# A change to a kernel

A Trainium2 kernel in raw Bass. Each change is traced through the code before it is run; then its result is given, and at the end why.

## The inputs

From the reference program:

~~~python
D_MODEL = 1024
BATCH = 1
SEQ = 1024
DEPTH = 2
DEC_BATCH = 8
DEC_SEQ = 8
PAST_LEN = 1024
PAGE_SIZE = 128
HEAD_DIM = 64
N_EVEN = (DEPTH + 1) // 2
N_ODD = DEPTH // 2
NSA_HEADS = 8
NSA_KV = 2
NSA_REP = NSA_HEADS // NSA_KV
CMP_STRIDE = 16
CMP_BLOCK = 2 * CMP_STRIDE
CMP_HIDDEN = 2 * HEAD_DIM
SEL_BLOCK = 64
N_SELECT = 16
WINDOW = 512
Q_BLOCK = 128
ROPE_DIM = HEAD_DIM // 4
ROPE_THETA = 500000.0
RWKV_HEADS = 8
RWKV_WIDTH = RWKV_HEADS * HEAD_DIM
LORA_W = 64
LORA_A = 64
LORA_G = 128
RWKV_GN_EPS = 64e-5
GLA_HEADS = 4
GLA_DK = D_MODEL // 2 // GLA_HEADS
GLA_DV = D_MODEL // GLA_HEADS
GLA_RANK = 16
GLA_TAU = 16.0
GLA_CHUNK = 64
D_FF = ((8 * D_MODEL // 3 + 255) // 256) * 256
NSA_Q = NSA_HEADS * HEAD_DIM
NSA_KVW = 3 * 2 * NSA_KV * HEAD_DIM
NSA_IN = NSA_Q + NSA_KVW + 3 * NSA_HEADS
RWKV_IN = 3 * RWKV_WIDTH + LORA_W + LORA_A + LORA_G
EVEN_IN = NSA_IN + RWKV_IN
MIX_WIDTH = NSA_Q + RWKV_WIDTH
GLA_KW = GLA_HEADS * GLA_DK
GLA_VW = GLA_HEADS * GLA_DV
~~~

The reference program's inputs, by name, type and shape:

~~~text
x_prompt: float32 [1, 1024, 1024]
x_sample: float32 [8, 8, 1024]
cache_nsa_kv: float32 [1, 80, 128, 4, 2, 64]
cache_nsa_win: float32 [1, 8, 512, 2, 2, 64]
state_rwkv: float32 [1, 8, 8, 64, 64]
state_rwkv_shift: float32 [1, 8, 1792]
state_gla: float32 [1, 8, 4, 128, 256]
page_table: int32 [8, 8]
norm_mix: float32 [2, 1024]
norm_ffn: float32 [2, 1024]
w_in_even: float32 [1, 1024, 3096]
nsa_qnorm: float32 [1, 64]
nsa_knorm: float32 [1, 3, 64]
cmp_w1: float32 [1, 2, 32, 64, 128]
cmp_w2: float32 [1, 2, 128, 64]
cmp_pe: float32 [1, 2, 32, 64]
rwkv_mu: float32 [1, 1792]
rwkv_w0: float32 [1, 512]
rwkv_wB: float32 [1, 64, 512]
rwkv_a0: float32 [1, 512]
rwkv_aB: float32 [1, 64, 512]
rwkv_gB: float32 [1, 128, 512]
rwkv_kk: float32 [1, 512]
rwkv_ka: float32 [1, 512]
rwkv_rk: float32 [1, 8, 64]
rwkv_ln_w: float32 [1, 512]
rwkv_ln_b: float32 [1, 512]
w_out_even: float32 [1, 1024, 1024]
w_in_odd: float32 [1, 1024, 3088]
gla_gate_up: float32 [1, 16, 512]
gla_gate_b: float32 [1, 512]
gla_norm: float32 [1, 256]
w_out_odd: float32 [1, 1024, 1024]
ffn_gate: float32 [2, 1024, 2816]
ffn_up: float32 [2, 1024, 2816]
ffn_down: float32 [2, 2816, 1024]
~~~

## The kernel

This version passes the check below. Parts that the changes do not touch are left out, as marked.

~~~python
from contextlib import ExitStack
import numpy as np
import concourse.bass as bass
from concourse import mybir
F32 = mybir.dt.float32
F32R = mybir.dt.float32r
I32 = mybir.dt.int32
BF16 = mybir.dt.bfloat16
ALU = mybir.AluOpType
ACT = mybir.ActivationFunctionType
AX = mybir.AxisListType.X
ds = bass.ds
P = 128
D = 1024
KT = D // P
NP = 1024
NB, SS = 8, 8
NS = NB * SS
TOK = NP + NS
HD = 64
FF = 2816
FT = FF // P
PARTS = ((0, 5), (5, 5), (10, 4), (14, 4), (18, 4))
CH = ((0, 384), (384, 384), (768, 320))
NCMP = 63
NSEL = 17
NEG = -1e30
KSETS = 3
QK = 512 + KSETS * P
NSAW = QK + KSETS * P + 24
RT = 14
EPS = 1e-6
GN_EPS = 64e-5
def _constants():
    i = np.arange(P)
    t64, c64 = i[:, None] % 64, np.arange(64)[None, :]
    same8 = (t64 // 8) == (c64 // 8)
    parts = {
        "ident": np.eye(P),
        "ones": np.ones((P, P)),
        "upto": (c64 >= t64) * 1.0,
        "upto8": (c64 >= t64) * same8 * 1.0,
        "bcol": np.broadcast_to((np.arange(8)[:, None] == c64[0][None, :] // 8) * 1.0, (P, 8, 64)),
        "brow": (t64 // 8 == np.arange(8)[None, :]) * 1.0,
        "scan": np.broadcast_to(np.where(np.arange(TOK) < NP, np.arange(TOK) % 64, np.arange(TOK) % 8)[None, :] != 0, (P, TOK)) * 1.0,
        "blk": (i[:, None] // 64 == i[None, :] // 64) * 1.0,
        "causal": np.where(i[None, :] <= i[:, None], 0.0, NEG),
        "window": np.where(i[None, :] > i[:, None], 0.0, NEG),
        "cmpmask": np.where(16 * np.arange(NCMP)[None, None, :] + 31 <= (i[:, None] + 128 * np.arange(8)[None, :])[:, :, None], 0.0, NEG),
        "seen": (i[:, None] >= 31) * 1.0,
        "id2": (t64 == c64) * 1.0,
        "below": (c64 < t64) * 1.0,
        "above": (c64 > t64) * 1.0,
        "below8": (c64 < t64) * same8 * 1.0,
        "above8": (c64 > t64) * same8 * 1.0,
        "smask": np.where(np.arange(8)[None, :] <= i[:, None] % 8, 0.0, NEG),
        "swmask": np.where(np.arange(8)[None, :] > i[:, None] % 8, 0.0, NEG),
        "selmap": ((16 * i[:, None] <= 64 * np.arange(NSEL)[None, :] + 63) & (16 * i[:, None] + 31 >= 64 * np.arange(NSEL)[None, :]) & (i[:, None] < NCMP)) * 1.0,
        "samerow": ((i[:, None] // 32 == i[None, :] // 32) & (i[:, None] % 8 == i[None, :] % 8)) * 1.0,
        "blkid": np.broadcast_to(np.arange(NSEL)[None, :] * 1.0, (P, NSEL)),
    }
    half = 8
    inv = (np.float32(500000.0) ** (-np.arange(half, dtype=np.float32) / np.float32(half))).astype(np.float32)
    pos = np.concatenate([np.arange(NP), 1024 + np.arange(NS) % SS, np.zeros(64)]).astype(np.float32)
    ang = pos[:, None] * inv[None, :]
    rope = np.concatenate([np.cos(ang), np.sin(ang)], axis=1).reshape(9, P, 16).transpose(1, 0, 2)
    parts["rope"] = rope
    return {k: np.ascontiguousarray(v, dtype=np.float32) for k, v in parts.items()}
GLA_CONST = ("ident", "ones", "upto", "upto8", "bcol", "brow", "scan")
PARAMS = (("mix", 16), ("ffn", 16), ("mu", 14), ("w0", 4), ("a0", 4), ("kk", 4), ("ka", 4), ("rk", 4),
# ... lines 71 to 76 stand in the diff
        self.waited = {}
    def mark(self, instruction):
        instruction.then_inc(self.sem, 1)
    def next(self, engine, n=1):
        who = str(engine.engine)
        self.waited[who] = self.waited.get(who, 0) + n
        engine.wait_ge(self.sem, self.waited[who])
def signals(nc, ctx, prefix, listed):
    return names(**{n: Signal(nc, ctx, prefix + n) for n in listed.split()})
def allocate(nc, ctx):
    sb = lambda name, shape: ctx.enter_context(nc.sbuf_tensor(name, shape, F32))
    sem = lambda n: ctx.enter_context(nc.semaphore(n))
    param = sb("param", [P, sum(n for _, n in PARAMS)])
    col, at = {}, 0
    for name, n in PARAMS:
        col[name] = param[:, at:at + n]
        at += n
    with ExitStack() as whole:
        resid = whole.enter_context(nc.sbuf_tensor("resid", [P, KT, TOK], F32))
    low = ctx.enter_context(nc.sbuf_tensor("resid_low", [P, KT, TOK], F32R))
    g = names(nc=nc, param=param, col=col, resid=resid, resid_low=low, mean=sb("mean", [P, P]))
    g.next_sum = g.next_square = None
    g.norm_signals = signals(nc, ctx, "norm_", "squares squared mean_ready root_ready rounded lowered summed next_squared next_summed normed")
    g.split_signals = signals(nc, ctx, "split_", "high both early")
    g.const_here, g.tokens_moved = sem("const_here"), sem("tokens_moved")
    g.window_copied, g.resid_stored, g.resid_back = sem("window_copied"), sem("resid_stored"), sem("resid_back")
    g.acts_here = [sem(f"acts_here{i}") for i in range(KT)]
    g.x_here, g.param_here = [sem(f"x_here{c}") for c in range(3)], sem("param_here")
    g.ff_sems = names(**{n: sem("ff_" + n) for n in (
        "gate_here", "up_here", "down_here0", "down_here1", "gate_hi", "up_hi", "down_hi", "gate_lo", "up_lo", "down_lo",
        "gate_done", "up_done", "down_done", "silu_done", "gate_out", "up_out", "down_out", "hid_ready")})
    g.out_sems = names(**{n: sem("wo_" + n) for n in ("here0", "here1", "hi", "lo", "done", "out")})
    g.ps = ctx.enter_context(nc.psum_tensor("ps", [P, 8, 512], F32))
    return g
def allocate_mixer(g, ctx, shapes):
    sb = lambda name, shape: ctx.enter_context(g.nc.sbuf_tensor(name, shape, F32))
    layer = g.layer
    const = sb(f"const{layer}", [P, sum(int(np.prod(s[1:])) for s in shapes.values())])
    items, at = {}, 0
    for name, s in shapes.items():
        n = int(np.prod(s[1:]))
        v = const[:, at:at + n]
        items[name] = v.rearrange("p (a b) -> p a b", b=s[2]) if len(s) == 3 else v
        at += n
    with ExitStack() as whole:
        act = whole.enter_context(g.nc.sbuf_tensor(f"act{layer}", [P, KT, TOK], F32))
    act_high = None
    if layer == 0:
        ctx.enter_context(g.nc.sbuf_tensor("act_place", [P, KT, TOK], F32))
    else:
        act_high = ctx.enter_context(g.nc.sbuf_tensor("act_high", [P, KT, TOK], F32R))
    m = names(nc=g.nc, next_sum=g.next_sum, next_square=g.next_square, const=const, tokens_moved=g.tokens_moved, resid_low=g.resid_low, resid_stored=g.resid_stored, resid_back=g.resid_back, spilled=g.spilled, col=g.col, resid=g.resid, mean=g.mean, ps=g.ps, norm_signals=g.norm_signals,
              const_here=g.const_here, acts_here=g.acts_here, x_here=g.x_here, param_here=g.param_here, layer=layer, act=act, act_high=act_high, shapes=shapes, **items)
    return m
def load_inputs(g, d):
    nc = g.nc
    with nc.Block() as block:
        @block.sync
        def _(sp):
            for c, (o, n) in enumerate(CH):
                sp.dma_start(g.resid[:, :, o:o + n], d.x[:, :, o:o + n]).then_inc(g.x_here[c], 16)
                if c == 0:
                    sp.dma_start(g.param[:, :], d.param).then_inc(g.param_here, 16)
        @block.gpsimd
        def _(pool):
            pool.memset(g.mean[:, :], 1.0 / D)
def products(pe, g, bank, hi, lo, k, xh, xl, first, last):
    passes = ((hi, xh), (lo, xh), (hi, xl))
    for i, (w, x) in enumerate(passes):
        for c, (o, n) in enumerate(CH):
            mm = pe.matmul(g.ps[:, bank + c, 0:n], w[:, k, :], x[:, o:o + n],
# ... lines 148 to 474 left out
def nsa_project(g, d, rw, c):
# ... lines 476 to 482 left out
    with ExitStack() as ctx:
# ... lines 484 to 494 left out
        product, squared, summed, root, scaled = sem("product"), sem("squared"), sem("summed"), sem("root"), sem("scaled")
# ... lines 496 to 529 left out
        def _(pe):
            def project(t, R):
                b = 3 * (t % 2)
                if t >= 2:
                    pe.wait_ge(scaled, t - 1)
# ... lines 535 to 554 left out
            def turn(t, R):
# ... lines 556 to 558 left out
                for j in range(7):
                    mm = pe.transpose(g.ps[:, 6 + j // 4, (j % 4) * P:(j % 4) * P + R], qk[t % 2][0:R, j * P:j * P + P],
                                      g.ident[0:R, 0:R])
# ... lines 562 to 571 left out
        def _(act):
# ... lines 573 to 580 left out
            for t, R in tiles:
# ... lines 582 to 590 left out
                if t >= 1:
                    act.wait_ge(scaled, t)
# ... lines 593 to 600 left out
        def _(dve):
# ... lines 602 to 623 left out
            for t, R in tiles:
# ... lines 625 to 641 left out
                dve.tensor_tensor(v, v, rn[0:R, 0, :].unsqueeze(2).to_broadcast([R, H, HD]), ALU.mult).then_inc(scaled, 1)
# ... lines 643 to 677 left out
def nsa_compress(g, d, c):
    nc = g.nc
    with ExitStack() as ctx:
# ... lines 681 to 709 left out
        def _(pe):
# ... lines 711 to 718 left out
            def hidden(s):
# ... lines 720 to 728 left out
                if s == 0:
                    pe.wait_ge(rows_here, 16 * 16)
                    for x in range(4):
                        for i in range(4):
                            mm = pe.transpose(g.ps[:, 4 + x, i * P:(i + 1) * P], rows[:, i, x, :], g.ident)
# ... lines 734 to 841 left out
def nsa_prompt(g, d):
# ... lines 843 to 848 left out
        return len(keys(t, part)) + part
    steps = [(y, a, min(4, 2 * size(y) - a)) for y in range(len(pairs)) for a in range(0, 2 * size(y), 4)]
    of_pair = [[x for x, s in enumerate(steps) if s[0] == y] for y in range(len(pairs))]
    with ExitStack() as ctx:
        sem = lambda s: ctx.enter_context(nc.semaphore("na_" + s))
        sb = lambda s, shape, dt=F32: ctx.enter_context(nc.sbuf_tensor("na_" + s, shape, dt))
        idle = g.resid[:, :, :].rearrange("p a n -> p (a n)")
        prob = [idle[:, 0:2048].rearrange("p (a n) -> p a n", n=1024), idle[:, 2048:3584].rearrange("p (a n) -> p a n", n=768)]
        probT = [idle[:, 3584:5632].rearrange("p (s n) -> p s n", n=P), idle[:, 5632:7168].rearrange("p (s n) -> p s n", n=P)]
        top = sb("top", [P, 4, 2])
        total = sb("total", [P, 4, 2])
        weight = sb("weight", [P, 4, 2])
        masks = sb("masks", [P, 3, P], BF16)
        cmpmask = sb("cmpmask", [P, 8, NCMP], BF16)
        scored, maxed, expd, scaled = sem("scored"), sem("maxed"), sem("expd"), sem("scaled")
        turned, moved = sem("turned"), sem("moved")
        masks_ready, blank, summed, stored = sem("masks_ready"), sem("blank"), sem("summed"), sem("stored")
        block = ctx.enter_context(nc.Block())
        ident, causal, window = (masks[:, x, :] for x in range(3))
        @block.sync
        def _(sp):
            sp.dma_start(g.pt[:, :], d.pages).then_inc(g.pt_here, 16)
            sp.wait_ge(g.pt_here, 16)
            for b in range(4):
                load_past(g, d, sp, b)
            sp.dma_start(g.newv[:, :, 0:2 * P], d.kv[NP:TOK, 512:768].rearrange("(b q) c -> q b c", q=SS)).then_inc(g.small_here, 16)
            sp.dma_start(d.gate_rows, g.gates[0:NS, 8, :]).then_inc(g.gates_out, 16)
            sp.wait_ge(g.gates_out, 16)
            for i in range(4):
                for b2 in range(2):
                    for h in range(8):
                        r0 = 64 * b2 + 8 * h
                        sp.dma_start(g.gate[r0:r0 + 8, i, :], d.gate_rows[(2 * i + b2) * 8:(2 * i + b2) * 8 + 8, 3 * h:3 * h + 3])\
                          .then_inc(g.small_here, 16)
            for b in range(4):
                sp.wait_ge(g.past_here[b], 9 * 16)
            sp.wait_ge(g.small_here, 65 * 16)
        @block.gpsimd
        def _(pool):
            for x in range(2):
                pool.memset(prob[1][:, x, 640 + NCMP:768], 0.0).then_inc(blank, 1)
        @block.tensor
        def _(pe):
            def scores(y):
                t, r, part = pairs[y]
                if y >= 1:
                    pe.wait_ge(expd, 2 * y)
                ks = keys(t, part)
                lo, n = ks[0] * P, len(ks) * P
                over = {len(ks) - 1: causal}
                if part == 1 and t >= 4:
                    over[0] = window
                f = [slice(64 * gr, 64 * gr + 64) for gr in range(2)]
                q = [g.qT[f[gr], r, t * P:t * P + P] for gr in range(2)]
                for a in range(0, n, 512):
                    m = min(512, n - a)
                    inside = [j for j in over if a <= j * P < a + m]
                    for gr in range(2):
                        mm = pe.matmul(g.ps[:, 2 * gr + a // 512, 0:m], q[gr], g.kT[f[gr], 1 + part, lo + a:lo + a + m], start=True, stop=not inside)
                for a in range(0, n, 512):
                    inside = [j for j in over if a <= j * P < a + min(512, n - a)]
                    for j in inside:
                        for gr in range(2):
                            mm = pe.matmul(g.ps[:, 2 * gr + a // 512, j * P - a:j * P - a + P], ident, over[j], start=False, stop=(j == inside[-1]))
                if part == 1:
                    out = [g.ps[:, 2 * gr + 1, 256:256 + NCMP] for gr in range(2)]
                    for gr in range(2):
                        pe.matmul(out[gr], q[gr], g.kcT[f[gr], 8, :], start=True, stop=False, skip_group_check=True)
                    for gr in range(2):
                        mm = pe.matmul(out[gr], ident, cmpmask[:, t, :], start=False, stop=True, skip_group_check=True)
                mm.then_inc(scored, 1)
            def turn(x):
# ... lines 921 to 929 stand in the diff
                    mm = pe.transpose(g.ps[:, 4 + x % 2, (j - a) * P:(j - a) * P + P], prob[part][:, gr, at:at + P], g.ident)
                mm.then_inc(turned, 1)
            def values(y):
                t, r, part = pairs[y]
                n = size(y)
                pe.wait_ge(moved, of_pair[y][-1] + 1)
                if r == 0 and part == 0 and t >= 2:
                    pe.wait_ge(stored, t - 1)
                for s in range(n):
                    for gr in range(2):
                        if part == 1 and s == n - 1:
                            v = g.vc[:, 8, gr, :]
                        else:
                            v = g.vtok[:, keys(t, part)[s], (1 + part) * P + 64 * gr:(1 + part) * P + 64 * gr + 64]
# ... lines 944 to 949 stand in the diff
                if y + 1 < len(pairs):
                    scores(y + 1)
                xs = of_pair[y]
                for x in xs[0:2]:
                    turn(x)
                if y >= 1:
                    values(y - 1)
                for x in xs[2:]:
                    turn(x)
            values(len(pairs) - 1)
        @block.scalar
        def _(act):
            def exponent(y, gr):
                t, r, part = pairs[y]
                i = 2 * y + gr
                n = len(keys(t, part)) * P
                b = 2 * gr
                act.wait_ge(maxed, i + 1)
                if y >= 2:
                    act.wait_ge(turned, of_pair[y - 2][-1] + 1)
                x = prob[part][:, gr, :]
                s = g.ps[:, b:b + 2, :].rearrange("p a n -> p (a n)")[:, 0:n]
                a = act.activation(x[:, 0:n], s, ACT.Exp, bias=top[:, i % 4, 0:1], accum_out=total[:, i % 4, 0:1])
                if part == 1:
                    a = act.activation(x[:, 640:640 + NCMP], g.ps[:, b + 1, 256:256 + NCMP], ACT.Exp, bias=top[:, i % 4, 1:2],
                                       accum_out=total[:, i % 4, 1:2])
                a.then_inc(expd, 1)
            def move(x):
                y, a, n = steps[x]
                part = pairs[y][2]
                act.wait_ge(turned, x + 1)
                if y >= 2:
                    act.wait_ge(summed, y - 1)
                act.activation(probT[part][:, a:a + n, :], g.ps[:, 4 + x % 2, 0:n * P].rearrange("p (a b) -> p a b", b=P), ACT.Copy)\
                   .then_inc(moved, 1)
            act.wait_ge(blank, 2)
            exponent(0, 0)
            exponent(0, 1)
            for y in range(len(pairs)):
                xs = of_pair[y]
                for gr in range(2):
                    for x in xs[gr:gr + 1]:
                        move(x)
                    if y + 1 < len(pairs):
                        exponent(y + 1, gr)
                for x in xs[2:]:
                    move(x)
        @block.vector
        def _(dve):
            def maxima(y, gr):
                t, r, part = pairs[y]
                i = 2 * y + gr
                n = len(keys(t, part)) * P
                b = 2 * gr
                dve.wait_ge(scored, y + 1)
                if y >= 2:
                    dve.wait_ge(expd, i - 3)
                s = g.ps[:, b:b + 2, :].rearrange("p a n -> p (a n)")[:, 0:n]
                m = dve.tensor_reduce(top[:, i % 4, 0:1], s, AX, ALU.max, negate=True)
                if part == 1:
                    m = dve.tensor_reduce(top[:, i % 4, 1:2], g.ps[:, b + 1, 256:256 + NCMP], AX, ALU.max, negate=True)
                m.then_inc(maxed, 1)
            def weights(y, gr):
                t, r, part = pairs[y]
                i = 2 * y + gr
                dve.wait_ge(expd, i + 1)
                gate = lambda c: g.gates[:, t, 3 * (4 * gr + r) + c:3 * (4 * gr + r) + c + 1]
                n = len(keys(t, part)) * P
                dve.reciprocal(weight[:, i % 4, 0:1 + part], total[:, i % 4, 0:1 + part])
                dve.drain()
                x = prob[part][:, gr, :]
                m = dve.tensor_scalar(x[:, 0:n], x[:, 0:n], weight[:, i % 4, 0:1], gate(1 + part), ALU.mult, ALU.mult)
# ... lines 1022 to 1024 left out
                m.then_inc(scaled, 1)
# ... lines 1026 to 1032 left out
            dve.tensor_copy(ident, g.ident)
# ... lines 1034 to 1050 left out
def nsa_sample(g, d):
    nc = g.nc
    with ExitStack() as ctx:
# ... lines 1054 to 1086 left out
        def _(pe):
# ... lines 1088 to 1111 left out
            def turn_compressed(i):
                pe.wait_ge(cmp_norm, i + 1)
                pe.transpose(g.ps[0:NCMP, 3, 256:256 + P], prob[:, 1536 + 16:1536 + 16 + NCMP], g.ident).then_inc(cmp_turned, 1)
# ... lines 1115 to 1120 left out
            def turn(i):
                pe.wait_ge(expd, i + 1)
                for a in range(14):
                    if a < 12:
                        mm = pe.transpose(g.ps[:, 4 + a // 4, (a % 4) * P:(a % 4) * P + P], prob[:, a * P:a * P + P], g.ident)
                    else:
                        c = 1536 + 8 * (a - 12)
                        mm = pe.transpose(g.ps[0:8, 7, (a - 12) * P:(a - 12) * P + P], prob[:, c:c + 8], g.ident)
# ... lines 1129 to 1147 left out
            def turn_output(i):
# ... lines 1149 to 1151 left out
                pe.transpose(g.ps[0:64, 7, 256:256 + P], o[:, :], g.ident).then_inc(o_turned, 1)
# ... lines 1153 to 1288 left out
def rwkv_mix(g, d, late):
    nc = g.nc
    with ExitStack() as ctx:
        sb = lambda s, shape: ctx.enter_context(nc.sbuf_tensor("rw_" + s, shape, F32))
        kept = lambda s, shape: late.enter_context(nc.sbuf_tensor("rw_" + s, shape, F32, side="right"))
        two = lambda s, shape: [sb(f"{s}{i}", shape) for i in range(2)]
        idle = g.resid[:, :, :]
# ... lines 1296 to 1301 left out
        b = names(
# ... lines 1303 to 1308 left out
            ar=[ar0[:, :, :, :], idle[:, 0:2, :].rearrange("p a (c x t) -> p (a c x t)", x=1, t=64).rearrange("p (c x t) -> p c x t", x=2, t=64)],
            spare=[ar0[:, :, :, :].rearrange("p c x t -> p (c x t)")[:, 0:TOK], idle[:, 0, :]],
            raw=[sb("raw", [P, TOK])[:, :], idle[:, 2, :]],
            v=[sb("v", [P, TOK])[:, :], idle[:, 3, :]],
            bt=[sb("bt", [P, TOK])[:, :], idle[:, 4, :]],
            kt=[sb("kt", [P, TOK])[:, :], idle[:, 5, :]],
            bonus=[sb("bonus", [P, TOK])[:, :], idle[:, 6, :]],
            y=[sb("y", [P, TOK])[:, :], idle[:, 7, :]],
# ... lines 1317 to 1323 left out
        h = signals(nc, ctx, "rh_", "scored masked tokens powers wg_ready wg_out u_ready u_out y_ready y_out s_ready s_out m8_s "
                    "lowered mixed squared rooted logged summed decayed factored spared bonus_in centered scaled shifted")
# ... lines 1326 to 1328 left out
        taken = [ctx.enter_context(nc.semaphore(f"rw_taken{i}")) for i in range(2)]
        rwkv_features(g, d, b, s, w_here, small, st_here, sq, rs)
        rwkv_heads(g, d, b, h, w_here, st_here, stored, y_stored, filled, taken)
        g.finished = range(s.product.sem.num, taken[1].num + 1)
# ... lines 1333 to 1526 left out
def rwkv_heads(g, d, b, s, w_here, st_here, stored, y_stored, filled, taken):
    nc = g.nc
    halves = [slice(0, 64), slice(64, P)]
    BANK = (2, 4)
# ... lines 1531 to 1544 left out
    place, count = {}, [0, 0]
    for j in range(4):
        for name, x in fills(j):
            place[j, name] = (x, count[x])
            count[x] += 1
    bank = lambda j, name: BANK[place[j, name][0]]
    mixed, squared, rooted, logged, summed, decayed = s.mixed, s.squared, s.rooted, s.logged, s.summed, s.decayed
    factored, spared, bonus_in, centered, scaled, shifted = s.factored, s.spared, s.bonus_in, s.centered, s.scaled, s.shifted
    def full(eng, j, name):
        x, n = place[j, name]
        eng.wait_ge(filled[x], n + 1)
    def free(eng, j, name):
        x, n = place[j, name]
        if n:
            eng.wait_ge(taken[x], n)
    def consumed(eng, j, name):
        x, n = place[j, name]
        eng.wait_ge(taken[x], n + 1)
    def fill_done(j, name, instruction):
        instruction.then_inc(filled[place[j, name][0]], 1)
    def took(j, name, instruction):
        instruction.then_inc(taken[place[j, name][0]], 1)
# ... lines 1567 to 1572 left out
    with nc.Block() as block:
# ... lines 1574 to 1603 left out
        def _(pe):
            def scores(j, i):
# ... lines 1606 to 1609 left out
                for c in range(n):
                    t = slice(64 * (c0 + c), 64 * (c0 + c) + 64)
                    art = ar[:, c0 + c, :, :].rearrange("p a t -> p (a t)")
                    for x, left in enumerate((bt, kt)):
                        for h in halves:
                            o = 256 * (c % 2) + P * x
                            pe.matmul(g.ps[h, c // 2, o:o + P], left[h, t], art[h, :], start=True, stop=True)
                    for h in halves:
                        pe.matmul(g.ps[h, 6, 64 * c:64 * c + 64], art[h, 0:64], bt[h, t], start=True, stop=True)
                for q in reversed(range(0, n, 2)):
                    m = min(2, n - q)
                    t = slice(64 * (c0 + q), 64 * (c0 + q + m))
                    if m == 2:
                        both = ar[:, c0 + q:c0 + q + 2, :, :].rearrange("p c a t -> p (c a t)")[:, 64:192]
                        pe.transpose(g.ps[:, 3 + q, 0:P], both, g.ident)
                    pe.transpose(g.ps[0:64, 3 + q, 0:P], ar[:, c0 + q, 0, :], g.ident)
                    for x, src in enumerate((bt, kt, v)):
                        mm = pe.transpose(g.ps[0:64 * m, 3 + q, P * x + P:P * x + 2 * P], src[:, t], g.ident)
# ... lines 1628 to 1652 left out
                    for c, f, to in tiles:
                        mm = pe.matmul(g.ps[to, c % 2, at + 64:at + P], b.lowi[f, c, :], up_[f, c, 1, :] if level else g.id2[f, :], start=True, stop=True)
                    if level < last:
                        for c, f, to in tiles:
                            mm = pe.matmul(g.ps[to, 5 + c % 2, at // 2:at // 2 + 64], up_[f, c, 0, :], b.low[f, c, :], start=True, stop=True)
                (s.wg_ready if level == 6 else s.powers).mark(mm)
            def through(j, i, c):
                up_, wg, st = b.up[ring(j, i)], b.wg[ring(j, i)], b.st[j % 2]
                if (j, i, c) != (0, 0, 0):
                    s.s_out.next(pe)
                    if c == 0:
                        s.y_out.next(pe)
                if i == 4:
                    s.wg_out.next(pe)
                    pe.wait_ge(st_here, 16 * (j + 1))
                pu = g.ps[:, 7, 0:64]
                for h in halves:
                    pe.matmul(pu[h, :], up_[h, c, 1, :], wg[h, c, 1, :], start=True, stop=False)
                if i == 4:
                    for q in range(NB):
                        for h in halves:
                            mm = pe.matmul(pu[h, :], b.m8[h, 0, q, :], b.st8[h, q, :], start=False, stop=(q == NB - 1))
                else:
                    for h in halves:
                        mm = pe.matmul(pu[h, :], wg[h, c, 0, :], st[h, :], start=False, stop=True)
                s.u_ready.mark(mm)
            def update(j, i, c):
                c0 = RWKV_GROUPS[i][0]
                tok, tri = b.tok[ring(j, i)], b.tri[ring(j, i)]
                s.u_out.next(pe)
                if i == 4:
                    pe.wait_ge(taken[0], sum(x == 0 for k in range(j + 1) for name, x in fills(k) if "bonus" not in name or k < j))
                if i == 4:
                    for q in range(NB):
                        ps = g.ps[:, BANK[0], 64 * q:64 * q + 64]
                        for h in halves:
                            pe.matmul(ps[h, :], b.m8[h, 2, q, :], b.u[h, :], start=True, stop=False)
                        for h in halves:
                            pe.matmul(ps[h, :], b.m8[h, 1, q, :], tok[h, c, 3, :], start=False, stop=False)
                        for h in halves:
                            mm = pe.matmul(ps[h, :], g.id2[h, :], b.st8[h, q, :], start=False, stop=True)
                else:
                    ps = g.ps[:, 7, 64:P]
                    for h in halves:
                        pe.matmul(ps[h, :], tok[h, c, 1, :], b.u[h, :], start=True, stop=False)
                    for h in halves:
                        mm = pe.matmul(ps[h, :], tok[h, c, 2, :], tok[h, c, 3, :], start=False, stop=True)
                s.s_ready.mark(mm)
                if i == 4:
                    s.m8_s.next(pe)
                py = g.ps[:, 7, 256 + 64 * c:256 + 64 * c + 64]
                for h in halves:
                    pe.matmul(py[h, :], b.u[h, :], tri[h, c, 1, :], start=True, stop=False)
                for h in halves:
                    pe.matmul(py[h, :], tok[h, c, 3, :], tri[h, c, 3, :], start=False, stop=False)
                if i == 4:
                    for q in range(NB):
                        for h in halves:
                            mm = pe.matmul(py[h, :], b.st8[h, q, :], b.m8[h, 1, q, :], start=False, stop=(q == NB - 1))
                else:
                    for h in halves:
                        mm = pe.matmul(py[h, :], b.st[j % 2][h, :], b.ar[j % 2][h, c0 + c, 1, :], start=False, stop=True)
                s.y_ready.mark(mm)
            def project(j, what, c, k0, k1):
                n = 5 + 3 * j + "krv".index(what)
                name = f"{what}{c}"
                o, m = CH[c]
                if k0 == 0:
                    if c == 0:
                        pe.wait_ge(w_here[n % 2], 16 * (n // 2 + 1))
                    free(pe, j, name)
# ... lines 1724 to 1734 stand in the diff
                single(j, name, b.lw[h, 0, P * of:P * of + P], b.lora[h, 0, :])
            def mean(j, c):
                single(j, f"mean{c}", g.blk, b.y[(j - 1) % 2])
            def var(j, c):
                if c == 0:
                    centered.next(pe)
                single(j, f"var{c}", g.blk, b.bt[(j - 1) % 2])
            def gate(j, c):
                single(j, f"gate{c}", b.lw[:, 1, P * (j - 1):P * j], b.lora[:, 1, :])
            def length(j, c):
                if c == 0:
                    squared.next(pe)
                single(j, f"kk{c}", g.blk, b.e[:, :])
            def bonus(j, c):
                if c == 0:
                    bonus_in.next(pe)
                    pe.wait_ge(s.s_out.sem, 17 * (j + 1))
                single(j, f"bonus{c}", g.blk, b.r[:, :])
            def early(j, c):
# ... lines 1754 to 1768 stand in the diff
                    project(j, "k", 0, 3, 6)
                if x == 2:
                    project(j, "k", 0, 6, 8)
                    early(j, 0)
                if x == 3:
                    early(j, 1)
                    project(j, "k", 1, 0, 2)
                if x == 4:
                    early(j, 2)
                    project(j, "k", 1, 2, 4)
                if x == 5:
                    project(j, "k", 1, 4, 7)
                if x == 6:
                    project(j, "k", 1, 7, 8)
                    project(j, "k", 2, 0, 2)
                if x == 7:
                    project(j, "k", 2, 2, 5)
                if x == 8:
                    project(j, "k", 2, 5, 8)
                if x == 9:
                    project(j, "r", 0, 0, 2)
                    later(j, 0)
                if x == 10:
                    project(j, "r", 0, 2, 4)
                    later(j, 1)
                if x == 11:
                    project(j, "r", 0, 4, 6)
                    later(j, 2)
                if x == 12:
                    project(j, "r", 0, 6, 8)
                    project(j, "r", 1, 0, 1)
                if x == 13:
                    project(j, "r", 1, 1, 4)
                if x == 14:
                    project(j, "r", 1, 4, 7)
                if x == 15:
                    project(j, "r", 1, 7, 8)
                    length(j, 0)
                if x == 16:
                    length(j, 1)
                    project(j, "r", 2, 0, 2)
                if x == 17:
                    length(j, 2)
                    project(j, "r", 2, 2, 4)
                if x == 18:
                    project(j, "r", 2, 4, 7)
                if x == 19:
                    project(j, "r", 2, 7, 8)
                    project(j, "v", 0, 0, 2)
                if x == 20:
                    project(j, "v", 0, 2, 5)
                if x == 21:
                    project(j, "v", 0, 5, 8)
                if x == 22:
                    project(j, "v", 1, 0, 3)
                if x == 23:
                    project(j, "v", 1, 3, 6)
                if x == 24:
                    project(j, "v", 1, 6, 8)
                if 24 <= x <= 26 and j >= 1:
                    gate(j, x - 24)
                if x == 25:
                    project(j, "v", 2, 0, 2)
                if x == 26:
                    project(j, "v", 2, 2, 4)
                if x == 27:
                    project(j, "v", 2, 4, 7)
                if x == 28:
                    project(j, "v", 2, 7, 8)
                if 29 <= x <= 31 and j < 2:
                    for name in (("nz0", "nz1"), ("nz2", "na0"), ("na1", "na2"))[x - 29]:
                        decay(j, name, j + 2)
                if x == 34:
                    bonus(j, 0)
                    bonus(j, 1)
                if x == 35:
                    bonus(j, 2)
# ... lines 1846 to 1851 stand in the diff
                    s.wg_out.next(pe)
                    scores(j, i + 1)
                    for c in range(4):
                        through(j, i, c)
                        if c == 0:
                            beside(j, 8 * i)
                        inverse(j, i + 1, 2 * c)
                        if c >= 1:
                            beside(j, 8 * i + 2 * c)
                        update(j, i, c)
                        inverse(j, i + 1, 2 * c + 1)
                        beside(j, 8 * i + 2 * c + 1)
                else:
                    through(j, 4, 0)
# ... lines 1866 to 1872 stand in the diff
                            beside(j, 33 + level)
            s.s_out.next(pe)
            s.y_out.next(pe)
        @block.scalar
        def _(act):
            def tokens(j, i):
                n = size(i)
                s.scored.next(act)
                for q in reversed(range(0, n, 2)):
                    turned = g.ps[:, 3 + q, :].rearrange("p (x h t) -> p h x t", x=4, h=2)
                    for p in range(min(2, n - q)):
                        for h in range(2):
                            a = act.activation(b.tok[ring(j, i)][halves[h], q + p, :, :], turned[halves[p], h, :, :], ACT.Copy)
                    s.tokens.mark(a)
            def outputs(j, i):
                c0, n = RWKV_GROUPS[i]
                s.s_out.next(act, n)
                if i == 0 and j >= 2:
                    act.wait_ge(y_stored, 16 * (j - 1))
                s.y_out.mark(act.activation(b.y[j % 2][:, 64 * c0:64 * (c0 + n)], g.ps[:, 7, 256:256 + 64 * n], ACT.Copy))
            def raw(j, what, c):
                n = 3 * j + "krv".index(what)
                name = f"{what}{c}"
                o, m = CH[c]
                full(act, j, name)
                if c == 0 and n >= 2:
                    act.wait_ge(mixed.sem, n - 1)
                took(j, name, act.activation(b.raw[n % 2][:, o:o + m], g.ps[:, bank(j, name), 0:m], ACT.Copy))
            def sigmoid(j, name, of):
                c = int(name[-1])
                o, m = CH[c]
                z = "z" in name
                full(act, j, name)
                a = act.activation((b.lw_ if z else b.a)[:, o:o + m], g.ps[:, bank(j, name), 0:m], ACT.Sigmoid, bias=g.col["w0" if z else "a0"][:, of:of + 1])
                took(j, name, a)
            def logs():
                act.drain()
                logged.mark(act.activation(b.lw_[:, :], b.lw_[:, :], ACT.Copy, scale=-float(np.exp(-0.5))))
            def decay(j, x):
                if x == 0:
                    summed.next(act)
                    a = act.activation(b.lw_[:, :], b.lw_[:, :], ACT.Exp)
                if x == 1:
                    a = act.activation(b.kt[j % 2], b.cum[:, :], ACT.Exp, scale=-1.0)
                if x == 2:
                    act.drain()
                    a = act.activation(b.cum[:, :], b.cum[:, :], ACT.Exp)
                decayed.mark(a)
            def beside(j, x):
                q = j - 1
                if 10 <= x <= 12 and j >= 1:
                    c = x - 10
                    o, m = CH[c]
                    full(act, j, f"var{c}")
                    took(j, f"var{c}", act.activation(b.bt[q % 2][:, o:o + m], g.ps[:, bank(j, f"var{c}"), 0:m], ACT.Sqrt,
                                                      bias=g.col["gneps"], scale=1.0 / HD))
                if x == 17 and j >= 1:
                    scaled.next(act)
                    shifted.mark(act.activation(b.y[q % 2], b.y[q % 2], ACT.Identity, bias=g.col["lnb"][:, q:q + 1], scale=g.col["lnw"][:, q:q + 1]))
                if j == 3:
                    return
                if j == 0:
                    if 3 <= x <= 5:
                        sigmoid(0, f"z{x - 3}", 1)
                    if x == 6:
                        logs()
                    if x == 9:
                        decay(1, 0)
                    if 10 <= x <= 12:
                        sigmoid(0, f"a{x - 10}", 1)
                    if 13 <= x <= 14:
# ... lines 1944 to 2004 left out
        def _(dve):
            def masks(j, i):
# ... lines 2007 to 2051 left out
            def update(j, i, c):
# ... lines 2053 to 2055 left out
                if i == 4:
                    s.m8_s.mark(dve.tensor_tensor(b.m8[:, 1, :, :], b.ar[j % 2][:, 16, 1, :].unsqueeze(1).to_broadcast([P, NB, 64]), g.bcol, ALU.mult))
                    s.y_ready.next(dve)
                    m = dve.tensor_tensor(b.st8[:, :, :], g.ps[:, BANK[0], :].rearrange("p (q t) -> p q t", t=64),
# ... lines 2060 to 2083 left out
            def beside(j, x):
# ... lines 2085 to 2087 left out
                if j >= 1:
# ... lines 2089 to 2104 left out
                    if x == 16:
                        dve.drain()
                        scaled.mark(dve.tensor_tensor(y, y, bt, ALU.mult))
# ... lines 2108 to 2177 left out
            masks(0, 0)
            for level in range(7):
                inverse(0, 0, level)
            for j, i in order:
                after = follows(j, i)
                if i < 4:
                    masks(j, i + 1)
# ... lines 2185 to 2191 left out
                else:
                    beside(j, 32)
                    through(j, 4, 0)
                    if after:
                        masks(*after)
# ... lines 2197 to 2204 left out
def gla_mix(g, d, const_size):
    nc = g.nc
    with ExitStack() as ctx:
# ... lines 2208 to 2211 left out
        with ExitStack() as first:
            first.enter_context(nc.sbuf_tensor("gl_norm_before", [P, const_size - here_size + 2 * TOK + 16], F32))
# ... lines 2214 to 2230 left out
        t = signals(nc, ctx, "gl_", "soft shifted exped keys outer o_ready o_out state kt8_ready qe8_ready rooted scaled drafted rounded")
# ... lines 2232 to 2234 left out
def gla_heads(g, d, b, s, signal, here, first_here, small, st_here, st_stored, st8_stored, o_stored, rs):
# ... lines 2236 to 2238 left out
    soft, shifted, exped, keys, rooted, scaled = signal.soft, signal.shifted, signal.exped, signal.keys, signal.rooted, signal.scaled
# ... lines 2240 to 2250 left out
    place, order = {}, []
    taken = [0, 0]
    for h in phases:
        for x in sequence(h):
            if x[0] != "S":
                taken[by_vector(x)] += 1
                place[h, x] = (len(order), taken[by_vector(x)])
                order.append((h, x))
    def bank(h, x):
        return g.ps[:, 4 + place[h, x][0] % 4, :]
    def full(eng, h, x):
        eng.wait_ge(s.filled, place[h, x][0] + 1)
    def consumed(eng, h, x):
        eng.wait_ge(s.taken_d if by_vector(x) else s.taken_a, place[h, x][1])
    def free(eng, h, x):
        n = place[h, x][0]
# ... lines 2267 to 2291 left out
    def used(eng, u):
# ... lines 2293 to 2296 left out
        elif name[0] in "KQ":
            full(eng, n - 1, name[0] + "2")
        elif name[0] in "AB":
# ... lines 2300 to 2309 left out
    with nc.Block() as block:
# ... lines 2311 to 2369 left out
        def _(pe):
# ... lines 2371 to 2415 left out
            def step(h, t):
# ... lines 2417 to 2419 left out
                if t < 8:
                    if t >= 1:
                        state.next(pe, 2)
                    elif h >= 1:
# ... lines 2424 to 2446 left out
            for h in phases:
                n, q = h + 1, h - 1
                for x in sequence(h):
# ... lines 2450 to 2454 left out
                    if kind == "N":
                        raw = b.raw[q % 2]
                        pe.wait_ge(scaled.sem, 3 * q + (3 if t == 4 else 1 + t % 2))
                        free(pe, h, x)
                        if t < 4:
                            for r in range(4):
                                mm = pe.transpose(out[:, r * P:r * P + P], raw[:, 4 * (t % 2) + r, P * (t // 2):P * (t // 2) + P], g.ident)
                        else:
                            for y in range(2):
                                mm = pe.transpose(out[:, NS * y:NS * y + NS], raw[0:NS, 8, P * y:P * y + P], g.ident[0:NS, 0:NS])
# ... lines 2465 to 2481 left out
                    if kind == "F":
# ... lines 2483 to 2491 left out
                        done(pe.transpose(out[0:R, P:2 * P], b.kd[:, t * P:t * P + R], g.ident))
        @block.scalar
        def _(act):
# ... lines 2495 to 2503 left out
            def roots(q):
                act.drain()
                if q >= 1:
                    act.wait_ge(scaled.sem, 3 * q)
# ... lines 2508 to 2586 left out
        def _(dve):
# ... lines 2588 to 2609 left out
            def scale(q):
# ... lines 2611 to 2615 left out
                for y in range(2):
                    part = raw[:, 4 * y:4 * y + 4, :]
                    scaled.mark(dve.tensor_tensor(part, part, b.root[:, 4 * y:4 * y + 4].unsqueeze(2).to_broadcast([P, 4, 256]), ALU.mult))
                scaled.mark(dve.tensor_scalar(raw[0:NS, 8, :], raw[0:NS, 8, :], b.root[0:NS, 8:9], None, ALU.mult))
# ... lines 2620 to 2821 left out
~~~

## The check

Each version is built for the chip and then run in the instruction-level simulator with its race detector on. The run must end, and the outputs must be finite and agree with the reference within bounds. A version can fail by a data race, a semaphore race, a deadlock, NaN or inf, wrong values, a read of memory that it has not written, or a refusal by the build. The simulator fills memory that was never written with NaN and refuses most reads of bytes that still belong to an earlier tile.

## Change 1, to the kernel above

~~~diff
--- before.py
+++ after.py
@@ -71,6 +71,9 @@
           ("lnw", 4), ("lnb", 4), ("gb", 4), ("gn", 2), ("eps", 1), ("gneps", 1))
 def names(**items):
     return type("Names", (), items)()
+def constant_products(pe, out, left, right, n):
+    for _ in range(n):
+        pe.matmul(out, left, right, start=True, stop=True)
 class Signal:
     def __init__(self, nc, ctx, name):
         self.sem = ctx.enter_context(nc.semaphore(name))
@@ -921,9 +924,11 @@
                 y, a, n = steps[x]
                 t, r, part = pairs[y]
                 m = size(y)
-                pe.wait_ge(scaled, 2 * y + (a + n - 1) // m + 1)
                 if x >= 2:
                     pe.wait_ge(moved, x - 1)
+                if t < 4:
+                    constant_products(pe, g.ps[:, 4 + x % 2, 0:3 * P], ident, masks[:, :, :].rearrange("p a n -> p (a n)"), 1)
+                pe.wait_ge(scaled, 2 * y + (a + n - 1) // m + 1)
                 for j in range(a, a + n):
                     gr, s = divmod(j, m)
                     at = 640 if part == 1 and s == m - 1 else s * P
@@ -944,6 +949,7 @@
                         mm = pe.matmul(g.ps[64 * gr:64 * gr + 64, 6 + t % 2, r * P:r * P + P], v, probT[part][:, gr * n + s, :],
                                        start=(part == 0 and s == 0), stop=(part == 1 and s == n - 1))
                 mm.then_inc(summed, 1)
+            constant_products(pe, g.ps[:, 7, 0:P], g.ident, g.ident, 8)
             pe.wait_ge(masks_ready, 1)
             scores(0)
             for y in range(len(pairs)):
@@ -1724,11 +1730,14 @@
                 for k in range(k0, k1):
                     mm = pe.matmul(g.ps[:, bank(j, name), 0:m], b.w[n % 2][:, k, :], g.act[:, k, o:o + m], start=(k == 0), stop=(k == KT - 1))
                 if k1 == KT:
+                    issued[place[j, name][0]] += 1
                     fill_done(j, name, mm)
+            issued = [0, 0]
             def single(j, name, left, right):
                 c = int(name[-1])
                 o, m = CH[c]
                 free(pe, j, name)
+                issued[place[j, name][0]] += 1
                 fill_done(j, name, pe.matmul(g.ps[:, bank(j, name), 0:m], left, right[:, o:o + m], start=True, stop=True))
             def decay(j, name, of):
                 h = slice(0, 64) if "z" in name else slice(64, P)
@@ -1754,15 +1763,23 @@
                 decay(j, f"z{c}", 1) if j == 0 else mean(j, c)
             def later(j, c):
                 decay(j, f"a{c}", 1) if j == 0 else var(j, c)
+            def idle(n):
+                if issued[1]:
+                    pe.wait_ge(taken[1], issued[1])
+                constant_products(pe, g.ps[:, BANK[1], 384:512], g.ident, g.ident, n)
             def beside(j, x):
                 if j == 3:
                     if 2 <= x <= 4:
                         early(j, x - 2)
-                    if 9 <= x <= 11:
+                    elif 9 <= x <= 11:
                         later(j, x - 9)
-                    if 24 <= x <= 26:
+                    elif 24 <= x <= 26:
                         gate(j, x - 24)
+                    else:
+                        idle(2)
                     return
+                if x == 33 or x >= 36:
+                    idle(2)
                 if x == 0:
                     project(j, "k", 0, 0, 3)
                 if x == 1:
@@ -1846,6 +1863,7 @@
             scores(0, 0)
             for level in range(7):
                 inverse(0, 0, level)
+                idle(2)
             for j, i in order:
                 after = follows(j, i)
                 if i < 4:
@@ -1866,7 +1884,9 @@
                     beside(j, 32)
                     if after:
                         scores(*after)
+                    idle(2)
                     update(j, 4, 0)
+                    idle(2)
                     if after:
                         for level in range(7):
                             inverse(*after, level)
~~~

### Trace

1. The hunks, in order.
- H1 adds `constant_products`: n matmuls with `start=True, stop=True` and no increment.
- H2, `turn(x)` in nsa_prompt: for `t < 4`, one bf16 filler into bank `4 + x % 2`, columns 0:384, reading `masks`. The `scaled` wait moves below it.
- H3: eight fp32 fillers into bank 7, columns 0:128, ahead of the `masks_ready` wait.
- H4, `project` and `single`: a build-time counter `issued` per fill bank.
- H5: `idle(n)` waits on `taken[1]` for `issued[1]`, then writes bank `BANK[1]` = 4, columns 384:512. It is called from `beside` at j == 3 (else branch), at x == 33 and at x >= 36.
- H6: `idle(2)` after each `inverse(0, 0, level)` of the prologue.
- H7: `idle(2)` after `scores(*after)` and again after `update(j, 4, 0)`.

2. H1 and H2, operands. `ident` is `masks[:, 0, :]`, bf16, 128 by 128. The moving operand is 384 bf16 columns and the output is 384 fp32 columns inside one bank. H3 and H5 use fp32 128 by 128 operands. `masks` is written by VectorE (`dve.tensor_copy(ident, g.ident)`), and PE passes `pe.wait_ge(masks_ready, 1)` before `scores(0)`, so before every `turn`. The other mask copies are left out; `scores` reads slices 1 and 2 behind that same wait.

3. H2, can the filler hit bank `4 + x % 2` while ScalarE reads it? The reader is `move(x)`, which increments `moved`. For x = 2 (bank 4) the wait is `moved >= 1`, so move(0) is done. For x = 3 (bank 5) it is `moved >= 2`. For x = 0 and 1 no earlier reader exists in this block. The transposes follow, and the Trainium skill, page "PSUM — Partial Sum Buffer", states that matmuls start and complete in program order. Each transpose overwrites its 128 columns, and `move` reads only `0:n * P`, all transposed. The `scaled` wait still stands before the first transpose. Swapping two waits with nothing signalled between them creates no cycle. `pe.wait_ge(moved, x - 1)` closes this one.

4. H3, bank 7. `values` uses bank `6 + t % 2`, so bank 7 is first used at t = 1, later in PE order, with `start=(part == 0 and s == 0)`. No reader of bank 7 runs before `summed` reaches those pairs. `g.ident` is already read in nsa_project. The fillers leave finite data that the start matmuls overwrite.

5. H4 and the wait in `idle`. `issued[1]` counts fills whose last matmul has been issued, and each fill gets one `took`, so `taken[1] >= issued[1]` means that the fill in bank 4 has been read. Fills are at most 384 columns wide (`CH`), so columns 384:512 hold no fill data. The wait counts fill readers only. It does not by itself cover every other user of bank 4.

6. Who else uses bank 4? In RWKV `scores`, the transposes go to `g.ps[:, 3 + q, ...]` for `q in reversed(range(0, n, 2))`. For n = 4, q = 2 gives bank 5 and q = 0 gives bank 3. For n = 1 only bank 3 is used. With 17 chunks and four `through` calls per group, n is at most 4, and `range(0, n, 2)` gives only even q, so q = 1 never occurs. The score matmuls use banks `c // 2` = 0 and 1, and bank 6. `inverse` uses `c % 2` (0, 1) and `5 + c % 2` (5, 6). `through` and `update` use bank 7 and `BANK[0]` = 2. The readers match: `tokens` reads `3 + q` (3, 5), `outputs` reads bank 7, and VectorE's state update reads `BANK[0]`. In the printed lines bank 4 belongs to the fills alone, so the suspected clash with `tokens` at H7 does not arise.

7. Does `start=True` in `idle` break an open accumulation in bank 4? The same skill page says a first-in-group matmul clears the written bits of the whole bank on the quadrants it touches. An `idle` between two pieces of one `project` would therefore lose a partial sum. The pieces for j < 3 run as follows: k0 at x = 0 to 2, k1 at 3 to 6, k2 at 6 to 8, r0 at 9 to 12, r1 at 12 to 15, r2 at 16 to 19, v0 at 19 to 21, v1 at 22 to 24, v2 at 25 to 28. The last closes with `project(j, "v", 2, 7, 8)` at x = 28. `idle` occurs at x = 33, at x >= 36, and in H7 after `beside(j, 32)`, all past 28. For j == 3, `beside` returns before any `project`, and the other fills are single matmuls. H6 precedes `beside(0, ...)`. No group is open at any call.

8. Can the new waits deadlock?
- H6: `issued[1]` is 0, so no wait is emitted. If `beside(0, 0)` opens k0 in bank 4 afterwards, it does so with `start=(k == 0)`.
- H7, j < 2: the latest fills are `nz0` to `na2` at x = 29 to 31. j = 2 has v2 at x = 28 and the gates at 24 to 26. `update` at i == 4 already waits on `taken[0]` for all non-bonus fills of head j in the other bank, at nearly the same point. The first `idle` comes after `scores(*after)` and `through(j, 4, 0)`, so readers queued behind `tokens` or `masks(*after)` have their signals.
- `bonus(j, 0..2)` is issued at x = 34 and 35. `idle` at x = 36 (level 3) needs any bonus fill in bank 4 taken. VectorE must take it without needing a later `inverse` level.
- j == 3: `early` at x = 2, 3, 4 is followed by `idle` at x = 5, `later` at 9 to 11 by `idle` at 12, and `gate` at 24 to 26 by `idle` at 27. ScalarE takes `var{c}` at x = 10 + c, so var2 is taken at its x = 12. With 12 = 8·1 + 2·2, PE reaches `beside(j, 12)` after `through(j, 1, 2)` and `inverse(j, 2, 4)`. In heads 1 and 2, PE at x = 12 does `free` for r1, a wait of the same kind.
- `fills` and the ScalarE and VectorE loop orders are left out, so whether a reader sits behind a later PE signal cannot be settled from the printed lines.

9. The `elif` chain: the ranges 2 to 4, 9 to 11 and 24 to 26 are disjoint, so the same calls are emitted as before. The fillers carry no increment, so every `filled`, `turned`, `scored` and `Signal` count is unchanged. No SBUF or PSUM space is added.

10. Weighing. No printed line shows a race, a broken accumulation or an illegal operand. The riskiest new access is the `idle` write into bank 4 while ScalarE or VectorE reads a fill there. It is closed by `pe.wait_ge(taken[1], issued[1])`, with step 6 showing no other user of that bank. The remaining risk is a deadlock on that wait at x = 36 or in head 3, which rests on omitted lines, and after it an unseen reader of bank 4. The forecast is that the version passes.

Verdict before the run: it passes the check (chance of passing: 70 in 100).

### Result

The version passed the check.

## Why change 1 passed

A near version failed with a data race:

~~~text
PsumBankConflict: PSUM bank conflict (core 0): PE WRITE(ps) and the earlier Activation READ(ps) both use PSUM bank 4, partitions 0-31, and nothing orders them: the earlier instruction is Activation instruction #123 and engine PE is only synchronized with Activation instructions through #121.
Prior Instruction I-5753 : ACT Activation wait:S[rw_filled1]>=14 out=[dt.float32@rw_a_set+768:[[1088, 128], [1, 320]]] in=[dt.float32@ps_set+2048:[[4096, 128], [1, 320]], dt.float32@param_set+52:[[82, 128], [1, 1]], 1, 0] func=ActivationFunctionType.Sigmoid  update:S[rw_taken1]++1
[cut]
~~~

From that version to this one:

~~~diff
--- before.py
+++ after.py
@@ -1731,9 +1731,12 @@
                     mm = pe.matmul(g.ps[:, bank(j, name), 0:m], b.w[n % 2][:, k, :], g.act[:, k, o:o + m], start=(k == 0), stop=(k == KT - 1))
                 if k1 == KT:
+                    issued[place[j, name][0]] += 1
                     fill_done(j, name, mm)
+            issued = [0, 0]
             def single(j, name, left, right):
                 c = int(name[-1])
                 o, m = CH[c]
                 free(pe, j, name)
+                issued[place[j, name][0]] += 1
                 fill_done(j, name, pe.matmul(g.ps[:, bank(j, name), 0:m], left, right[:, o:o + m], start=True, stop=True))
             def decay(j, name, of):
@@ -1762,4 +1765,6 @@
                 decay(j, f"a{c}", 1) if j == 0 else var(j, c)
             def idle(n):
+                if issued[1]:
+                    pe.wait_ge(taken[1], issued[1])
                 constant_products(pe, g.ps[:, BANK[1], 384:512], g.ident, g.ident, n)
             def beside(j, x):
@@ -1774,6 +1779,6 @@
                         idle(2)
                     return
-                if x in (32, 33) or x >= 36:
-                    idle(3 if x == 32 else 2)
+                if x == 33 or x >= 36:
+                    idle(2)
                 if x == 0:
                     project(j, "k", 0, 0, 3)
~~~

The place most exposed was `idle(n)`, which writes `g.ps[:, BANK[1], 384:512]`, bank 4, the bank that every second-slot fill uses. A fill is at most 384 columns wide, so the filler shares no bytes with it, but the rule is per bank and quadrant. The Trainium skill, page "PSUM — Partial Sum Buffer", states that two engines in one bank and quadrant at once collide even at different columns; the message names the bank and partitions 0-31, not an address.

The near version had no wait in `idle`. Its message pairs a PE write with a Sigmoid that reads 320 columns from bank 4 (offset 2048 = 4 × 512), waits on `rw_filled1` >= 14 and increments `rw_taken1`. It writes `rw_a` at 768, so it is the a-gate for chunk 2, likely `na2`, issued at x = 31. The PE write is cut from the message; it is likely the `idle(3)` at x == 32. Real fills are protected by `free`, which waits on `taken`.

This version counts completed fills in `issued` and adds `pe.wait_ge(taken[1], issued[1])`, so each filler follows the last read of bank 4. It also drops the call at x == 32; which of the two edits was needed alone was not run.

On a chip. No chip run of this version is shown, and a pass in the simulator leaves that open.

The trace in hindsight. Steps 5 and 6 decided it: the wait on `taken[1]` covers the fill readers, and no other printed user of bank 4 exists. 

Several steps rested on left-out lines: step 2 on the mask copies and the place of the `masks_ready` increment, step 6 on `RWKV_GROUPS` (n at most 4) and the unprinted start of `inverse`, step 5 on the `took` calls that are not printed (one per fill), step 8 on `fills` and the ScalarE and VectorE orders. The pass settles, in the simulator, both open doubts: no deadlock on the new wait at x = 36 or in head 3, and no unordered reader of bank 4.

To carry over. When filler matmuls are added into unused columns of a PSUM bank that also holds live results, check that each one waits for the last ScalarE or VectorE read of that bank, because disjoint columns do not avoid a conflict. Check too that no `start=True` filler falls inside an open accumulation in that bank.
